# A change to a kernel

A Trainium2 kernel in raw Bass. Each change is traced through the code before it is run; then its result is given, and at the end why.

## The inputs

From the reference program:

~~~python
D_MODEL = 1024
BATCH = 1
SEQ = 256
DEPTH = 1
DEC_BATCH = 8
DEC_SEQ = 4
PAST_LEN = 2048
PAGE_SIZE = 128
D_MIX = D_MODEL
W_RWKV = D_MIX // 2
N_R = 64
H_R = W_RWKV // N_R
LORA_W = D_MODEL // 16
LORA_A = D_MODEL // 16
LORA_G = D_MODEL // 8
R_PROJ = 3 * W_RWKV + LORA_W + LORA_A + LORA_G
GN_EPS = 64e-5
W_GDN = D_MIX - W_RWKV
D_G = 128
H_G = W_GDN // D_G
GDN_CONV_DIM = 3 * W_GDN
CONV_W = 4
G_PROJ = GDN_CONV_DIM + W_GDN + 2 * H_G
P_TOT = R_PROJ + G_PROJ
GDN_CHUNK = 64
N_MEM = 256
H_X = 4
D_X = D_MODEL // H_X
N_EXPERTS = 32
TOP_K = 4
D_FF = D_MODEL
SWIGLU_LIMIT = 7.0
SWIGLU_ALPHA = 1.702
MOE_BLOCK = 128
RMS_EPS = 1e-6
kernel_name = 'hymba_rwkv7_gdn_memx_moe_step'
F32 = jnp.float32
~~~

The reference program's inputs, by name, type and shape:

~~~text
x_prompt: float32 [1, 256, 1024]
x_sample: float32 [8, 4, 1024]
mem_prompt: float32 [1, 256, 1024]
state_rwkv: float32 [1, 8, 8, 64, 64]
state_rwkv_shift: float32 [1, 8, 1792]
state_gdn: float32 [1, 8, 4, 128, 128]
state_gdn_conv: float32 [1, 8, 3, 1536]
cache_mem_k: float32 [1, 8, 256, 4, 256]
cache_mem_v: float32 [1, 8, 256, 4, 256]
norm_mix: float32 [1, 1024]
w_in: float32 [1, 1024, 3848]
mu_shift: float32 [1, 1792]
w0: float32 [1, 512]
w2_decay: float32 [1, 64, 512]
a0: float32 [1, 512]
a2_iclr: float32 [1, 64, 512]
g2_gate: float32 [1, 128, 512]
k_k: float32 [1, 512]
k_a: float32 [1, 512]
r_k: float32 [1, 8, 64]
lnx_w: float32 [1, 512]
lnx_b: float32 [1, 512]
conv_w: float32 [1, 4, 1536]
a_log: float32 [1, 4]
dt_bias: float32 [1, 4]
gdn_norm_w: float32 [1, 128]
w_out: float32 [1, 1024, 1024]
norm_cross: float32 [1, 1024]
norm_mem: float32 [1, 1024]
wq_x: float32 [1, 1024, 1024]
wk_x: float32 [1, 1024, 1024]
wv_x: float32 [1, 1024, 1024]
wo_x: float32 [1, 1024, 1024]
norm_ffn: float32 [1, 1024]
router_w: float32 [1, 1024, 32]
router_b: float32 [1, 32]
w1_e: float32 [1, 32, 1024, 2048]
b1_e: float32 [1, 32, 2048]
w2_e: float32 [1, 32, 1024, 1024]
b2_e: float32 [1, 32, 1024]
final_norm: float32 [1024]
~~~

## The kernel

This version passes the check below. Parts that the changes do not touch are left out, as marked.

~~~python
import math
from contextlib import ExitStack
import concourse.bass as bass
from concourse import mybir
F32 = mybir.dt.float32
I32 = mybir.dt.int32
ALU = mybir.AluOpType
ACT = mybir.ActivationFunctionType
AXX = mybir.AxisListType.X
P = 128
D = 1024
KC = D // P
TP, NB, TS = 256, 8, 4
NS = NB * TS
T = TP + NS
TILES = [(0, P), (P, P), (TP, NS)]
HR, NR = 8, 64
HG, DG = 4, 128
PAIRS = HR * NR // P
R_PROJ = 3 * HR * NR + 256
# ... lines 21 to 26 left out
CR = 64
# ... lines 28 to 31 left out
HX, DX = 4, 256
# ... lines 33 to 39 left out
class Count:
    def __init__(self, sem):
        self.sem, self.n = sem, 0
# ... lines 43 to 46 left out
    def step(self, eng, ins):
        self.inc(ins)
        eng.wait_ge(self.sem, self.n)
# ... lines 50 to 55 left out
def semaphores(nc, st, prefix):
    made = []
    def make(name):
        made.append(nc.alloc_semaphore(f"{prefix}_{name}"))
# ... lines 60 to 66 left out
        def sb(st, name, shape, dt=F32, side="left"):
            return st.enter_context(nc.sbuf_tensor(name, shape, dt, side=side))
        ps = outer.enter_context(nc.psum_tensor("ps", [P, 8, 512], F32))
        ident = sb(outer, "ident", [P, P])
# ... lines 71 to 82 left out
class Ahead:
    def __init__(self, nc, a, outer, sb):
        self.nc, self.a, self.outer, self.sb = nc, a, outer, sb
    def start(self):
        sem = semaphores(self.nc, self.outer, "ah")
# ... lines 88 to 90 left out
        self.wa = self.sb(self.outer, "wa", [P, KC, D], side="right")
    def half(self, sp, dst, name, done, j):
        v = self.a[name][0].rearrange("(c p) n -> p c n", c=KC)
        cols = slice(512 * j, 512 * j + 512)
        sp.dma_start(dst[:, :, cols], v[:, :, cols]).then_inc(done[j], 16)
# ... lines 96 to 98 left out
    def whole(self, sp, dst, name, done):
        sp.dma_start(dst[:, :, :], self.a[name][0].rearrange("(p c) n -> p c n", c=KC)).then_inc(done, 16)
# ... lines 101 to 121 left out
    st = ExitStack()
# ... lines 123 to 135 left out
def mix_heads(nc, a, out, ahead, sb, ps, ident, ones, x, g8, eps, m, st):
    m.lvl = sb(st, "lvl", [P, 7, P])
    m.tri = sb(st, "tri", [P, P])
    m.tr64 = sb(st, "tr64", [P, 2, P])
    m.tr4 = sb(st, "tr4", [P, 2, P])
    m.stri = sb(st, "stri", [P, P])
    m.head64 = sb(st, "head64", [P, P])
# ... lines 143 to 151 stand in the diff
    m.bv = sb(st, "bv", [P, PAIRS, T])
    m.plast = sb(st, "plast", [P, PAIRS, NCR + NB])
    m.be = sb(st, "be", [P, NCR * PAIRS, CR])
    m.ka = sb(st, "ka", [P, NCR * PAIRS, CR])
    m.ar = sb(st, "ar", [P, NCR * PAIRS, 2, CR])
    m.rs = sb(st, "rs", [P, 16 * 2 * NS])
    m.be_s, m.ka_s = (m.rs[:, 256 * j:256 * j + 256].rearrange("p (q j t) -> p q j t", q=2, j=2) for j in range(2))
    m.ar_s = m.rs[:, 512:1024].rearrange("p (q i j t) -> p q i j t", q=2, i=2, j=2)
# ... lines 160 to 167 left out
    m.rowc_out, m.state_out, m.sst_out, m.last_out = (keep(n) for n in ("rowc_out", "state_out", "sst_out", "last_out"))
    m.last_r = m.rs[:, 512:512 + PAIRS * NR].rearrange("p (q v) -> p q v", q=PAIRS)
    m.hTm = sb(st, "hTm", [P, KC, NM])
    states = st.enter_context(ExitStack())
    m.stage_in, m.sst_in = (semaphores(nc, states, "st")(n) for n in ("stage_in", "sst_in"))
    m.kv = MemoryKV(nc, a, out, sb(st, "wkv", [P, MemoryKV.NW, KC, DX]), keep, ident, ps, m.hTm, *kv_views(m.kvb))
    m.stage_c = sb(states, "stage_c", [P, PAIRS, NB, NR], side="right")
# ... lines 175 to 180 left out
        m.mst = sb(states, "mst", [P, PAIRS, NB, NR], side="right")
# ... lines 182 to 190 left out
class Piece:
    def __init__(self, kind, i, group, at, n):
        self.kind, self.i, self.group, self.at, self.n = kind, i, group, at, n
# ... lines 194 to 197 left out
        at = 0
        for kind, i, w in tiles:
# ... lines 200 to 210 left out
def front(nc, a, out, sb, ps, ident, ones, x, g8, eps, m):
    with ExitStack() as st:
        sem = semaphores(nc, st, "in")
        lvl, tri, tr64, tr4, stri, head64, blk4, bm4 = m.lvl, m.tri, m.tr64, m.tr4, m.stri, m.head64, m.blk4, m.bm4
# ... lines 215 to 221 left out
        row = rc[0:1 + NB, 0:R_PROJ]
# ... lines 223 to 255 left out
        wl = sb(st, "wl", [P, 3, HR * NR])
        rkc = sb(st, "rkc", [P, PAIRS])
        v_s = sb(st, "v_s", [P, 2, 2, 2 * NS])
# ... lines 259 to 265 stand in the diff
                                   for part in (m.kvb, rw3) for j in range(3))
        cv = m.kvb[:, 0:C_TILES * WC].rearrange("p (i w) -> p i w", i=C_TILES)
        th = [rw3[:, j * HG * WC:(j + 1) * HG * WC].rearrange("p (i w) -> p i w", i=HG) for j in range(2)]
# ... lines 269 to 278 left out
        th_ready, z_done, z_t, wl_ready = (sem(n) for n in ("th", "z", "z_t", "wl"))
# ... lines 280 to 285 left out
        th_v, sq, sqd, gss, groot, inv_ok, spread, n_ok, zth = (
            sem(n) for n in ("th_v", "gsq", "sqd", "gss", "groot", "inv_ok", "spread", "n_ok", "zth"))
# ... lines 288 to 290 left out
        with nc.Block() as block:
            @block.sync
            def _(sp):
# ... lines 294 to 301 left out
                rows = [("mu_shift", V_MU, 14), ("a0", V_A0, 4), ("k_k", V_KK, 4), ("k_a", V_KA, 4),
# ... lines 303 to 324 left out
                for g in range(NG, len(cols)):
                    sp.wait_ge(prj, 1 + max(t for t, q in enumerate(seq) if q.group == g - NG))
                    load_w(sp, g)
                    if 10 <= g < 10 + PAIRS:
                        p = g - 10
                        sp.wait_ge(mixed, 14)
                        for h in range(2):
                            for i in range(2):
                                for j in range(2):
                                    to, at = (slice(NR * h + NS * q, NR * h + NS * q + NS) for q in (j, i))
                                    src = xv[at, p, 0:TP].rearrange("d (c j t) -> d j c t", c=NCR, j=2)[:, j]
                                    sp.dma_start(v_sw[to, :, p, NS * i:NS * i + NS], src).then_inc(vs_in, 16)
                sp.wait_ge(moved, 1)
                sp.dma_start(out[3][0], row[0:1, :]).then_inc(stored, 16)
                sp.dma_start(out[9][0], row[1:1 + NB, :]).then_inc(stored, 16)
                sp.wait_ge(prj, 1 + max(t for t, q in enumerate(seq) if q.group == 13))
                for p in range(PAIRS):
                    for at, head, rows, cols_ in state_squares(p):
                        sp.dma_start(m.stage_c[at, p, :, rows],
                                     a["state_rwkv"][0, :, head, rows, cols_].rearrange("b v k -> v b k")).then_inc(
                            m.stage_in, 16)
                sp.wait_ge(prj, 1 + max(t for t, q in enumerate(seq) if q.group == 14))
# ... lines 347 to 349 left out
            def _(pool):
# ... lines 351 to 403 left out
            def _(pe):
# ... lines 405 to 539 left out
                def spread_norms(g):
# ... lines 541 to 543 left out
                    for i in range(HG):
                        r = slice(NS * i, NS * i + NS)
                        ins = nc.tensor.matmul(ps[:, 1 + i, 0:WV], first[r, g, :], nrm[r, g, 0:WV], start=True, stop=True,
                                               tile_position=(NS * i, 0))
# ... lines 548 to 595 left out
            def _(act):
# ... lines 597 to 646 left out
                for t in range(len(seq)):
# ... lines 648 to 682 left out
                    elif t == 14:
                        act.wait_ge(cs_done, 5)
                        v = ps[:, 4, 0:256].rearrange("p (q j t) -> p q j t", q=4, j=2)
                        for dst, j, s in ((px, 0, 1.0), (pc, 1, 1.0), (pi, 1, -1.0)):
                            nc.scalar.activation(dst[:, :, TP:], v[:, :, j, :], ACT.Exp, scale=s).then_inc(p_ready, 1)
# ... lines 688 to 751 left out
            def _(dve):
# ... lines 753 to 782 left out
                def normalise(g, dst, tiles):
                    dve.wait_ge(spread, g + 1)
                    src, by = two(cv[:, tiles, :]), two(ps[:, 1:5, 0:WC])
                    to = dst[:, :, 0:TP], dst[:, :, TP:].rearrange("p h (b u) -> p h b u", b=NB)
                    for j in range(2):
                        ins = nc.vector.tensor_tensor(to[j], src[j], by[j], ALU.mult)
                    ins.then_inc(n_ok, 1)
# ... lines 790 to 854 left out
                for p in pairs:
                    ins = nc.vector.tensor_scalar(tmp[:, p, :], av[:, p, :], 1.0, vec[:, V_KA + p:V_KA + p + 1],
                                                  ALU.subtract, ALU.mult)
# ... lines 858 to 865 left out
                for t in range(10, 14):
                    mix(t)
                    if t < 12:
                        i = t - 10
                        dve.wait_ge(mem_root, i + 1)
                        d.step(dve, nc.vector.reciprocal(stat[:, i, 2:3], stat[:, i, 1:2]))
                        nc.vector.tensor_scalar(memx[:, i, :], memx[:, i, :], stat[:, i, 2:3], None,
# ... lines 873 to 883 stand in the diff
                products((("ar", 0, px, kk), ("be", 0, av, pi), ("ar", 1, pc, xr)))
                nc.vector.tensor_copy(m.plast[:, :, 0:NCR], pc[:, :, CR - 1:TP:CR])
                nc.vector.tensor_copy(m.plast[:, :, NCR:], pc[:, :, TP + TS - 1::TS])
                dve.wait_ge(mixed, 14)
                for p, b in enumerate((5, 0, 1, 2)):
# ... lines 889 to 922 left out
                nc.vector.tensor_tensor(sc[:, S_KT, :], sc[:, S_GL, :], sc[:, S_GC, :], ALU.subtract).then_inc(gm_ok, 1)
# ... lines 924 to 947 left out
                for k, tiles in enumerate((slice(0, 3), slice(3, 4))):
# ... lines 949 to 954 left out
def state_squares(p):
    for h in range(2):
        for i in range(2):
            for j in range(2):
                rows, cols_ = (slice(NS * q, NS * q + NS) for q in (j, i))
                yield slice(NR * h + NS * i, NR * h + NS * i + NS), 2 * p + h, rows, cols_
def over(ap, n, at=1):
    v = ap.unsqueeze(at)
    shape = list(v.shape)
# ... lines 964 to 977 stand in the diff
        n_done, n_ok, p_done, p_ok, q_done = (sem(n) for n in ("n_done", "n_ok", "p_done", "p_ok", "q_done"))
        row = (2, 0, 1)
        steps = [(lv, g) for lv in range(1, LV) for g in row]
        order = [(kind, lv, g) for lv in range(1, LV) for kind in "XZ" for g in row]
# ... lines 982 to 1046 stand in the diff
            ins.then_inc(done, 1)
        def levels(pe, kv_kept):
            for i, (kind, lv, g) in enumerate(order):
                if i >= 8:
                    k8, l8, g8 = order[i - 8]
                    pe.wait_ge(emptied[k8][g8], l8)
                elif i == 7:
# ... lines 1054 to 1077 stand in the diff
        self.tg_ok = tg_ok
        self.ready = [(z_ok[g], LV - 1) for g in range(2)]
class MemoryKV:
    NW = 2
    def __init__(self, nc, a, a_out, w, sem, ident, ps, hTm, kT, vtm):
        self.nc, self.ident, self.ps, self.hTm, self.kT, self.vtm = nc, ident, ps, hTm, kT, vtm
        self.w = w
        self.w_in = [sem(f"kv_in{j}") for j in range(self.NW)]
        self.summed, self.kept = sem("kv_sum"), sem("kv_kept")
        self.stored = [sem(f"kv_out{j}") for j in range(2)]
        self.k_out = a_out[6][0, 0].rearrange("(i p) h d -> p i h d", p=P)
        self.v_out = a_out[7][0, 0].rearrange("(i p) h d -> p i (h d)", p=P)
        self.src = [a[n][0].rearrange("(p c) n -> p c n", c=KC) for n in ("wk_x", "wv_x")]
        self.stages = [q for j in range(HX) for q in (("k", j), ("turn", j))] + [("v", j) for j in range(HX)]
        self.other = {("turn", 0): 3, ("turn", 1): 1, ("v", 1): 5}
    def at(self, kind, j):
        return self.stages.index((kind, j))
# ... lines 1095 to 1108 left out
        before = [s for s in self.stages[:self.at(kind, j)] if self.bank(s) == self.bank((kind, j))]
# ... lines 1110 to 1112 left out
    def second_half(self, pe, kind, j):
        self.part(pe, kind, j, 1).then_inc(self.summed, 1)
# ... lines 1115 to 1117 left out
    def bank(self, stage):
# ... lines 1119 to 1126 left out
    def turn(self, pe, j):
        pe.wait_ge(self.kept, self.at("turn", j))
        for u in range(2):
            for i in range(2):
                n = 2 * j + u
                ins = self.nc.tensor.transpose(self.ps[:, self.bank(("turn", j)), DX * u + P * i:DX * u + P * i + P],
                                               self.k_tm[:, j % 2, i, P * u:P * u + P], self.ident[:])
        ins.then_inc(self.summed, 1)
    def take(self, act, kind, j):
        act.wait_ge(self.summed, self.at(kind, j) + 1)
        src = self.ps[:, self.bank((kind, j)), :]
        if kind == "turn":
            ins = self.nc.scalar.copy(self.kT[:, 2 * j:2 * j + 2, :].rearrange("p n m -> p (n m)"), src)
        else:
            if kind == "k" and j >= 2:
                act.wait_ge(self.stored[j % 2], 16 * (j // 2))
            dst = self.k_tm[:, j % 2] if kind == "k" else self.vtm[:, :, DX * j:DX * j + DX]
            ins = self.nc.scalar.copy(dst, src.rearrange("p (i n) -> p i n", i=2))
        ins.then_inc(self.kept, 1)
def sample_step(nc, a, out, st, room, rows, ps, ident, ones, m):
    sem = semaphores(nc, st, "sa")
    kv, sst, mst, stage = m.kv, m.sst, m.mst, m.stage_c
    mb = room.take(2, 2, P)
    mk = room.take(2, 2, P)
    gmx = room.take(2, P)
# ... lines 1152 to 1156 left out
    tinv, ati = (room.take(3, P) for _ in range(2))
# ... lines 1158 to 1175 left out
    made, masked, in_ok, ct_ok, t_done, t_ok, x_done, x_ok, z_done, z_ok = (
        sem(n) for n in ("made", "masked", "si", "ct", "t", "t_ok", "x", "x_ok", "z", "z_ok"))
    kept, picked, back = sem("kept"), sem("picked"), sem("back")
    r_ok, r0_ok, zg_ok, vm_ok, small, ug_ok, un_ok, ym, um_ok, ugm_ok = (
        sem(n) for n in ("r", "r0", "zg", "vm", "small", "ug", "un", "ym", "um", "ugm"))
# ... lines 1181 to 1200 left out
    def fills(pool):
# ... lines 1202 to 1207 left out
        nc.gpsimd.tensor_tensor(sct[:, :, :], ati[:, :, :], over(m.lvl[:, 1, :], 3), ALU.mult).then_inc(ct_ok, 1)
        pool.wait_ge(ct_ok, 1)
    def products(pe):
# ... lines 1211 to 1233 left out
        pe.wait_ge(t_ok, 1)
# ... lines 1235 to 1240 left out
        ins.then_inc(z_done, 1)
# ... lines 1242 to 1244 left out
        pe.wait_ge(z_ok, 1)
# ... lines 1246 to 1248 left out
        pe.wait_ge(kv.kept, kv.at("turn", 0) + 1)
# ... lines 1250 to 1260 left out
        pe.wait_ge(rows.drop_ok, 2)
# ... lines 1262 to 1314 left out
    def updates(dve):
# ... lines 1316 to 1318 left out
        for q, dst in enumerate((mb, mk)):
            dve.wait_ge(mm, q + 1)
            nc.vector.tensor_tensor(dst[:, :, :, :].rearrange("p q j t -> p q (j t)"),
                                    ps[:, q, :].rearrange("p (q n) -> p q n", q=2),
                                    over(m.tr4[:, :, :].rearrange("p j t -> p (j t)"), 2), ALU.mult).then_inc(tm_ok, 1)
# ... lines 1324 to 1335 left out
        nc.vector.tensor_copy(ati[:, 0, :], gmx[:, 0, :]).then_inc(made, 1)
        dve.wait_ge(made, 1)
        dch.step(dve, nc.vector.tensor_tensor(tinv[:, :, :], ati[:, :, :], over(m.lvl[:, 0, :], 3), ALU.mult))
        nc.vector.tensor_tensor(tinv[:, :, :], over(ident[:], 3), tinv[:, :, :], ALU.subtract).then_inc(in_ok, 1)
# ... lines 1340 to 1350 left out
        dve.wait_ge(z_done, 1)
        nc.vector.tensor_tensor(tinv[:, :, :], tinv[:, :, :],
                                ps[:, 7, 0:3 * P].rearrange("p (u t) -> p u t", u=3), ALU.subtract).then_inc(z_ok, 1)
# ... lines 1354 to 1386 left out
        for p, b in enumerate((0, 1, 5, 7)):
            dve.wait_ge(upd, p + 1)
            nc.vector.tensor_tensor(mst[:, p].rearrange("p b v -> p (b v)"), ps[:, b, :],
                                    mst[:, p].rearrange("p b v -> p (b v)"), ALU.add).then_inc(upd_ok, 1)
# ... lines 1391 to 1393 left out
        for h in range(HG):
            if h == HG - 1:
                dve.wait_ge(upd_ok, 5)
                for p in range(PAIRS):
                    nc.vector.transpose(stage[:, p].rearrange("p b k -> p (b k)"),
                                        mst[:, p].rearrange("p b v -> p (b v)")).then_inc(back, 1)
# ... lines 1400 to 1406 left out
    def copies(act):
# ... lines 1408 to 1410 left out
        nc.scalar.copy(stt[:, :, :].rearrange("p u t -> p (u t)"), ps[:, 7, 0:3 * P]).then_inc(t_ok, 1)
        kv.take(act, "k", 0)
        act.wait_ge(x_done, 1)
        nc.scalar.copy(sxt[:, :, :].rearrange("p u t -> p (u t)"), ps[:, 3, 0:3 * P]).then_inc(x_ok, 1)
# ... lines 1415 to 1430 left out
    s.stores, s.fills, s.products, s.updates, s.copies = stores, fills, products, updates, copies
    s.gst_ok, s.back, s.picked, s.mm = gst_ok, back, picked, mm
    return s
class DecayRows:
    def __init__(self, nc, ps, ones, m, sem):
        NG = 2 * HG
# ... lines 1437 to 1440 left out
        gb_ok, row_done, drop_ok, pow_ok, late, mask_ok = (sem(n) for n in ("gb", "row", "drop", "pow", "late", "mask"))
# ... lines 1442 to 1450 left out
        def sums(pe):
            for i in range(2):
# ... lines 1453 to 1456 left out
                ins.then_inc(row_done, 1)
        def drops(dve):
            dve.wait_ge(m.rowc_out, 32)
            for i in range(2):
                dve.wait_ge(row_done, i + 1)
# ... lines 1462 to 1484 left out
        self.gb_ok, self.row_done, self.drop_ok, self.mask_ok, self.pair = gb_ok, row_done, drop_ok, mask_ok, pair
class Room:
    def __init__(self, ap):
        self.ap, self.at = ap, 0
    def take(self, *shape):
        n = math.prod(shape)
        v = self.ap[:, self.at:self.at + n]
        self.at += n
        if len(shape) == 1:
            return v
        axes = "abc"[:len(shape)]
        return v.rearrange(f"p ({' '.join(axes)}) -> p {' '.join(axes)}", **dict(zip(axes[1:], shape[1:])))
def states_and_chunks(nc, a, out, sb, ps, ident, ones, m):
    with ExitStack() as st:
        sem = semaphores(nc, st, "pc")
        area = sb(st, "area", [P, 7584])
        rows = DecayRows(nc, ps, ones, m, sem)
        s = sample_step(nc, a, out, st, Room(area[:, :]), rows, ps, ident, ones, m)
# ... lines 1503 to 1505 left out
            nc.release_semaphore(old)
        def clear(pool):
            for old in cleared:
# ... lines 1509 to 1515 stand in the diff
                        for j in range(2))
        tinv = sst_flat[:, 0:NU * CR].rearrange("p (u t) -> p u t", u=NU)
        tinvg = sst_flat[:, NU * CR:NU * CR + NG * P].rearrange("p (u t) -> p u t", u=NG)
        mk = yt_flat[:, 0:NU * P].rearrange("p (u j t) -> p u j t", u=NU, j=2)
# ... lines 1520 to 1526 stand in the diff
                 + [("mb", c) for c in range(2, NCR)] + [("mk", c) for c in range(NCR)]
                 + [(w, i) for w in ("bt", "at") for i in range(2)])
        by_act = [q for q in order if q[0] in ("kt", "vt", "bt", "at")]
        by_dve = [q for q in order if q not in by_act]
        turns = (4, 0, 1, 5, 7, 6, 2, 3)
        bank = {q: turns[i % 8] for i, q in enumerate(order)}
        free = {0: (s.gst_ok, 2), 1: (s.gst_ok, 2), 5: (s.gst_ok, 3), 7: (s.gst_ok, 3), 2: (s.gst_ok, 4), 3: (s.gst_ok, 4),
                6: (m.kv.kept, 1 + m.kv.at("turn", HX - 1))}
        def store_states(sp):
            for p in range(PAIRS):
                sp.wait_ge(s.back, p + 1)
                for at, head, rows, cols_ in state_squares(p):
                    sp.dma_start(out[8][0, :, head, rows, cols_].rearrange("b v k -> v b k"),
                                 m.stage_c[at, p, :, rows]).then_inc(m.state_out, 16)
        def products(pe):
            for i, q in enumerate(order):
                if i >= 8:
                    old = order[i - 8]
                    if old in by_act:
                        pe.wait_ge(a_done, by_act.index(old) + 1)
                    else:
                        pe.wait_ge(v_done, by_dve.index(old) + 1)
# ... lines 1549 to 1577 left out
            pe.wait_ge(v_done, 1 + by_dve.index([q for q in order if bank[q] == 6][-1]))
            m.kv.product(pe, "v", 0)
            pe.wait_ge(v_done, len(by_dve))
            pe.wait_ge(a_done, len(by_act))
        def mask_products(dve):
            dve.wait_ge(s.back, PAIRS)
            for q in by_dve:
                dve.wait_ge(pe_done, order.index(q) + 1)
                b = ps[:, bank[q], :]
                if q[0] == "gm":
                    dve.wait_ge(rows.mask_ok, 2)
                    u = 4 * q[1] + 2 * q[2]
                    nc.vector.tensor_tensor(gmx[:, u:u + 2].rearrange("p u j t -> p (u j t)"), b, rows.pair(u),
                                            ALU.mult).then_inc(v_done, 1)
                else:
                    u = PAIRS * q[1]
                    dst = mb if q[0] == "mb" else mk
                    nc.vector.tensor_tensor(dst[:, u:u + PAIRS], b.rearrange("p (u j t) -> p u j t", u=PAIRS, j=2),
                                            over(m.tr64h[:, :, :], PAIRS), ALU.mult).then_inc(v_done, 1)
            dve.wait_ge(m.sst_out, 16 * HG)
            dve.wait_ge(v_done, len(by_dve))
            inv.starts(dve)
        def keep_turns(act):
            def turn(q):
                act.wait_ge(pe_done, order.index(q) + 1)
                b = ps[:, bank[q], :]
                for h in range(HG):
                    u = 4 * q[1] + h
                    if q[0] == "kt":
                        ins = nc.scalar.activation(kt[:, u, :], b[:, P * h:P * h + P], ACT.Copy,
                                                   scale=m.sc[:, S_KT, u:u + 1])
                    elif q[0] == "vt":
                        ins = nc.scalar.copy(vt[:, u, :], b[:, P * h:P * h + P])
                if q[0] in ("bt", "at"):
                    dst = be_tm if q[0] == "bt" else ka_tm
                    ins = nc.scalar.copy(dst[:, 8 * q[1]:8 * q[1] + 8, :].rearrange("p u d -> p (u d)"), b)
                ins.then_inc(a_done, 1)
            for q in by_act[:4]:
                turn(q)
            act.wait_ge(m.sst_out, 16 * HG)
            for q in by_act[4:]:
                turn(q)
# ... lines 1620 to 1628 stand in the diff
        ms = be_flat[:, 0:512].rearrange("p (i q v) -> p i q v", i=2, q=PAIRS)
        ss = m.rs[:, 0:HG * DG].rearrange("p (h v) -> p h v", h=HG)
        rr, un = (be_flat[:, at:at + 256].rearrange("p (q v) -> p q v", q=PAIRS) for at in (512, 768))
# ... lines 1632 to 1638 left out
        def each(w, sem_):
            for j in range(HG):
                prods = w(j)
                for k, (dst, lhs, rhs) in enumerate(prods):
                    ins = nc.tensor.matmul(dst, lhs, rhs, start=(k == 0), stop=(k == len(prods) - 1))
# ... lines 1644 to 1666 left out
        def scan_my(pe, c):
# ... lines 1668 to 1673 left out
            each_head(lambda p: ([(ps[:, 2, cols[p]], m.ar[:, u0 + p, 1, :], ms[:, c % 2, p, :])] if c else []) + [
                (ps[:, 2, cols[p]], mk[:, u0 + p, 1, :], m.v_c[:, u0 + p, :]),
                (ps[:, 2, cols[p]], mb[:, u0 + p, 1, :], un[:, p, :])], y_done)
# ... lines 1677 to 1685 left out
        def new_rr(act, c):
            act.wait_ge(r_done, c + 1)
            nc.scalar.copy(flat(rr), ps[:, 0, 0:256]).then_inc(r_ok, 1)
        with nc.Block() as block:
            @block.sync
            def _(sp):
# ... lines 1692 to 1697 stand in the diff
            def _(pool):
                s.fills(pool)
                clear(pool)
# ... lines 1701 to 1708 stand in the diff
                products(pe)
                inv.levels(pe, (m.kv.kept, 1 + m.kv.at("v", 0)))
                scan_r(0)
                inv.join_p(pe)
                for ready in inv.ready:
                    pe.wait_ge(*ready)
                scan_u(pe, 0)
                inv.join_q(pe)
                scan_my(pe, 0)
                pe.wait_ge(inv.tg_ok, 1)
# ... lines 1719 to 1751 left out
            def _(act):
# ... lines 1753 to 1757 left out
                for c in range(NCR):
# ... lines 1759 to 1766 left out
                    if c == 1:
                        act.wait_ge(o_done, 1)
                        nc.scalar.copy(flat(m.y_g[:, 0:4, :]), ps[:, 7, :]).then_inc(o_ok, 1)
                    act.wait_ge(y_done, c + 1)
                    nc.scalar.copy(flat(m.y_r[:, PAIRS * c:PAIRS * c + PAIRS, :]), ps[:, 2, 0:256]).then_inc(y_ok, 1)
# ... lines 1772 to 1774 left out
            def _(dve):
# ... lines 1776 to 1815 left out
def read_out(nc, out, sb, ps, ident, eps, m, ahead):
    with ExitStack() as st:
        sem = semaphores(nc, st, "ro")
# ... lines 1819 to 1827 left out
        with nc.Block() as block:
            @block.sync
            def _(sp):
                sp.dma_start(out[2][0, 0].rearrange("(q h) v k -> (h v) q k", h=2), m.last_r).then_inc(m.last_out, 16)
                ahead.half(sp, ahead.wa, "w_out", ahead.out_in, 0)
# ... lines 1833 to 1839 stand in the diff
            @block.gpsimd
            def _(pool):
                nc.gpsimd.memset(ye[:, :, :], 0.0).then_inc(zeroed, 1)
                zero_dead(nc, st)
            @block.scalar
            def _(act):
# ... lines 1846 to 1848 left out
                m.kv.take(act, "v", 1)
# ... lines 1850 to 1852 left out
                m.kv.take(act, "v", 2)
            @block.vector
            def _(dve):
                d.step(dve, nc.vector.tensor_reduce(mom[:, 0, :], y[:, :, :], AXX, ALU.add))
# ... lines 1857 to 1859 left out
                nc.vector.tensor_reduce(mom[:, 1, :], sqr, AXX, ALU.add).then_inc(v_ok, 1)
                dve.wait_ge(v_ok, 1)
                d.step(dve, nc.vector.tensor_tensor(sqg, g[:, :, :], g[:, :, :], ALU.mult))
                nc.vector.tensor_reduce(mom[:, 3, 0:9], sqg, AXX, ALU.add).then_inc(v_ok, 1)
# ... lines 1864 to 1866 left out
                nc.vector.tensor_tensor(y[:, 0:16, :], y[:, 0:16, :], over(mom[:, 2, 0:16], NR, 2), ALU.mult).then_inc(
# ... lines 1868 to 1875 left out
                nc.vector.tensor_tensor(g[:, :, :], g[:, :, :], over(mom[:, 3, 0:9], DG, 2), ALU.mult).then_inc(gok, 1)
# ... lines 1877 to 1901 left out
            def _(pe):
# ... lines 1903 to 1925 left out
def attention(nc, a, out, ahead, sb, ps, ident, ones, x, g8, stat, eps, m):
    with ExitStack() as st:
        sem = semaphores(nc, st, "at")
        oT = ahead.oT = sb(ahead.outer, "oT", [P, KC, T])
        with ExitStack() as s0:
# ... lines 1931 to 1940 left out
            with ExitStack() as s1:
# ... lines 1942 to 1946 left out
                by_dve = KC // 2
# ... lines 1948 to 1955 left out
                with nc.Block() as block:
                    @block.gpsimd
                    def _(pool):
# ... lines 1959 to 1962 left out
                    def _(sp):
# ... lines 1964 to 1973 left out
                    def _(pe):
# ... lines 1975 to 1982 left out
                        def turn(i):
                            n = TILES[i][1]
                            for c in range(KC):
                                nc.tensor.transpose(turned_at(i, c), x[:n, i, c::KC], ident[:n, :n]).then_inc(turned[i], 1)
                        prompt(0)
                        prompt(1)
                        for c in range(KC):
                            for j in range(4):
                                ins = nc.tensor.matmul(ps[NS * j:NS * j + NS, 4, 0:DX], yT[:, c, TP:T],
                                                       wout[:, c, DX * j:DX * j + DX], start=(c == 0), stop=(c == KC - 1),
                                                       tile_position=(0, NS * j))
# ... lines 1994 to 2031 left out
                    def _(act):
# ... lines 2033 to 2067 left out
                    def _(dve):
# ... lines 2069 to 2103 left out
                        for g in range(4):
                            dve.wait_ge(q_kept, 5 + g)
                            for k in range(4):
                                for r in range(2):
                                    to = qm[NS * g:NS * g + NS, 4 * r:4 * r + 4, :, k, 16 * r:16 * r + 16].rearrange(
# ... lines 2109 to 2116 left out
class Attend:
    def __init__(self, nc, sb, st, ps, ident, qT, kT, v, oT, rstd, hT, qm, cache, q_sum, q_kept):
        sem = semaphores(nc, st, "ax")
# ... lines 2120 to 2126 left out
        s_done, mx_ok, e_ok, n_ok, p_turned, t_ok, o_done, d = (
# ... lines 2128 to 2143 left out
        def tensor(pe):
# ... lines 2145 to 2193 left out
            for b in range(NB):
                vb, w = cache.v_at(b)
                pe.wait_ge(*w)
                for mt in range(2):
                    for h in range(HX):
                        r = slice(NS * h, NS * h + NS)
                        ins = nc.tensor.matmul(ps[r, 2, 0:DX], pm[:, mt, b, r], vb[:, mt, DX * h:DX * h + DX],
                                               start=(b == 0 and mt == 0), stop=(b == NB - 1 and mt == 1),
                                               tile_position=(0, NS * h))
# ... lines 2203 to 2274 left out
class Cache:
    def __init__(self, nc, a, sb, st, wb):
        sem = semaphores(nc, st, "ca")
        self.nc = nc
        own = sb(st, "kvc", [P, 9, 2 * D])
        self.slots = [own[:, j] for j in range(9)] + [wb[:, 2 * j:2 * j + 2, :].rearrange("p i n -> p (i n)")
                                                      for j in range(4)]
        self.first_in, self.late_in = ([sem(f"{n}_in{j}") for j in range(4)] for n in ("first", "late"))
        self.k_turned, self.q_ok = sem("k_turned"), sem("q_ok")
        self.kd = a["cache_mem_k"][0].rearrange("b (m q) (e f) (j u) -> b f j m (q e) u", m=NS, f=2, j=2)
        self.vd = a["cache_mem_v"][0].rearrange("b (i p) h d -> b p i (h d)", p=P)
# ... lines 2286 to 2304 left out
CAP = 64
# ... lines 2306 to 2314 left out
def experts(nc, a, out, ahead, sb, ps, ident, ones, x, g8, stat, eps):
    with ExitStack() as st:
        sem = semaphores(nc, st, "mo")
# ... lines 2318 to 2351 left out
        th_ok, at_ok, y_ok = (sem(n) for n in ("th_ok", "at_ok", "y_ok"))
# ... lines 2353 to 2363 left out
        whole = {0: x[:, 0, :], 1: x[:, 1, :], 2: xs}
# ... lines 2365 to 2405 left out
        def gather_samples(c, b):
            for j in range(4):
                r, m = slice(NS * j, NS * j + NS), CAP * (j % 2)
                ins = nc.tensor.matmul(ps[m:m + CAP, b + j // 2, 0:4 * CAP], hs[r, c, :],
                                       sel[r, 2].rearrange("p e t -> p (e t)"), start=False, stop=True,
                                       tile_position=(NS * j, m))
# ... lines 2412 to 2571 left out
                    def step(ins):
                        pool_c.step(pool, ins)
# ... lines 2574 to 2594 left out
                    def turn(i):
                        n = TILES[i][1]
                        for c in range(KC):
                            nc.tensor.transpose(turned_at(i, c), x[:n, i, c::KC], ident[:n, :n]).then_inc(turned[i], 1)
# ... lines 2599 to 3202 left out
    arrays, ins, outs = {}, {}, []
# ... lines 3204 to 3206 left out
        ins[name] = nc.dram_tensor(f"in_{name}_dram", arr.shape, _mybir.dt.from_np(arr.dtype),
                                   kind="ExternalInput").ap()
# ... lines 3209 to 3213 left out
~~~

## The check

Each version is built for the chip and then run in the instruction-level simulator with its race detector on. The run must end, and the outputs must be finite and agree with the reference within bounds. A version can fail by a data race, a semaphore race, a deadlock, NaN or inf, wrong values, a read of memory that it has not written, or a refusal by the build. The simulator fills memory that was never written with NaN and refuses most reads of bytes that still belong to an earlier tile.

## Change 1, to the kernel above

~~~diff
--- before.py
+++ after.py
@@ -143,9 +143,10 @@
     m.blk4 = sb(st, "blk4", [P, P])
     m.bm4 = sb(st, "bm4", [P, 4, NB])
     m.bmask = sb(st, "bmask", [P, NB])
-    m.lv64 = sb(st, "lv64", [P, 6, NR])
+    m.lv32 = sb(st, "lv32", [P, 5, NS])
     m.tr64h = sb(st, "tr64h", [P, 2, NR])
-    m.id64 = sb(st, "id64", [P, NR])
+    m.id32 = sb(st, "id32", [P, NS])
+    m.half = sb(st, "half", [P, 2])
     m.vec = sb(st, "vec", [P, V_ROWS])
     m.zt = sb(st, "zt", [P, HG, T])
     m.gate = sb(st, "gate", [P, PAIRS, T])
@@ -259,7 +260,7 @@
         cwh = sb(st, "cwh", [P, 48])
         gm = sb(st, "gm", [P, HG * NB])
         nrm = sb(st, "nrm", [P, 2, WC])
-        once = sb(st, "once", [P, NS])
+        once = m.id32
         first = sb(st, "first", [P, 2, P])
         rw3 = sb(st, "rw3", [P, 3 * PAIRS * T])
         pc, px, pi, av, kk, tmp = (part[:, j * PAIRS * T:(j + 1) * PAIRS * T].rearrange("p (q t) -> p q t", q=PAIRS)
@@ -873,11 +874,14 @@
                                                 ALU.mult).then_inc(mem_h, 1)
                 dve.wait_ge(masks.sem, masks.n)
                 nc.vector.tensor_reduce(m.bmask[:], bm4[:, :, :].rearrange("p m b -> p b m"), AXX, ALU.add)
+                d.step(dve, nc.vector.tensor_tensor(m.half[:, 0:1], lvl[:, 5, NS:NS + 1], lvl[:, 5, NR + NS:NR + NS + 1],
+                                                    ALU.add))
+                nc.vector.tensor_scalar(m.half[:, 1:2], m.half[:, 0:1], -1.0, 1.0, ALU.mult, ALU.add)
+                for lv in range(5):
+                    nc.vector.tensor_reduce(m.lv32[:, lv, :], lvl[:, lv, :].rearrange("p (j t) -> p t j", j=4), AXX, ALU.add)
                 for h in range(2):
                     r = slice(NR * h, NR * h + NR)
-                    nc.vector.tensor_copy(m.lv64[r, :, :], lvl[r, 0:6, r])
                     nc.vector.tensor_copy(m.tr64h[r, :, :], tr64[r, :, r])
-                    nc.vector.tensor_copy(m.id64[r, :], ident[r, r])
                 dve.wait_ge(k_ok, 1)
                 dve.wait_ge(p_ready, 3 * 4 + 3)
                 dve.wait_ge(z.sem, 4)
@@ -964,14 +968,16 @@
     shape[at] = n
     return v.broadcast_to(shape)
 class Inversion:
-    def __init__(self, nc, ps, ident, m, sem, flats, own, mb, gmx, tinv, tinvg):
-        NGR, U, LV = 3, 8, 6
+    def __init__(self, nc, ps, ident, m, sem, room, gone, mb, gmx, tinv, tinvg):
+        NGR, U, LV, W = 3, 8, 6, 32
         low, high = slice(0, NR), slice(NR, P)
-        ct, tt, xt = [flats[4], flats[5], own[0]], own[1:4], flats[0:3]
-        ct, tt, xt, (gd, tg) = ([v.rearrange("p (u t) -> p u t", u=U) for v in w] for w in (ct, tt, xt, own[4:6]))
-        at = [mb[:, 0:U, 0, :], mb[:, U:2 * U, 0, :], gd]
-        tr = [tinv[:, 0:U, :], tinv[:, U:2 * U, :], tg]
+        quarter = [slice(W * i, W * i + W) for i in range(4)]
+        at, tt, tr, ct = ([room.take(U, W) for _ in range(NGR)] for _ in range(4))
+        xt = [gone.take(U, W) for _ in range(NGR)]
+        joined = Room(room.ap[:, room.at - 2 * U * W:room.at]).take(U, NR)
+        upper, lower = m.half[:, 0:1], m.half[:, 1:2]
         gd_ok, cut, init, c_ok, tg_ok = sem("gd"), sem("cut"), sem("init"), sem("c_ok"), sem("tg_ok")
+        left_ok, at_ok = sem("left"), sem("at_ok")
         t_ok = [sem(f"t_ok{g}") for g in range(NGR)]
         x_done, x_ok = [sem(f"x_done{g}") for g in range(NGR)], [sem(f"x_ok{g}") for g in range(NGR)]
         z_done, z_ok = [sem(f"z_done{g}") for g in range(NGR)], [sem(f"z_ok{g}") for g in range(NGR)]
@@ -982,65 +988,85 @@
         emptied = {"X": x_ok, "Z": z_ok}
         bank = {q: (i + 7) % 8 for i, q in enumerate(order)}
         n_bank, p_bank, q_bank = (bank[q] for q in (("X", LV - 1, 2), ("Z", LV - 2, 1), ("Z", LV - 2, 0)))
-        def blocks(ap):
-            return ap.rearrange("p (u t) -> p u t", u=U)
+        def blocks(b):
+            return ps[:, b, :].rearrange("p (u t) -> p u t", u=U)
         def out_of(q):
-            return blocks(ps[:, bank[q], :])
-        def begin_cuts(pool, mb_ok, rows_done):
-            for k, (lv, g) in enumerate(steps):
+            return ps[:, bank[q], 0:U * W].rearrange("p (u t) -> p u t", u=U)
+        def across(g, i, u):
+            at_ = W * (1 - i % 2)
+            if g < 2:
+                return mb[quarter[i], U * g + u, 0, at_:at_ + W]
+            at_ += NR * (i // 2)
+            return gmx[quarter[i], u, 0, at_:at_ + W]
+        def begin_cuts(pool):
+            for k, (lv, g) in enumerate(steps[:-NGR]):
                 if lv > 1:
                     pool.wait_ge(x_done[g], lv - 1)
                 elif g == 2:
-                    pool.wait_ge(gd_ok, 2)
+                    pool.wait_ge(gd_ok, 4)
                 else:
-                    pool.wait_ge(*mb_ok[g])
-                    pool.wait_ge(*rows_done)
+                    pool.wait_ge(at_ok, g + 1)
                 if k:
                     pool.wait_ge(c_ok, k)
-                nc.gpsimd.tensor_tensor(ct[g], at[g], over(m.lv64[:, lv, :], U), ALU.mult).then_inc(c_ok, 1)
+                nc.gpsimd.tensor_tensor(ct[g], at[g], over(m.lv32[:, lv, :], U), ALU.mult).then_inc(c_ok, 1)
         def turn(g):
-            nc.vector.transpose(tt[g], tr[g]).then_inc(t_ok[g], 1)
+            nc.vector.transpose(tt[g].rearrange("p u t -> p (u t)"), tr[g].rearrange("p u t -> p (u t)")).then_inc(t_ok[g], 1)
         def starts(dve):
-            for g in range(NGR + 2):
-                if g < NGR:
-                    if g == 2:
-                        dve.wait_ge(gd_ok, 2)
-                    nc.vector.tensor_tensor(tr[g], at[g], over(m.lv64[:, 0, :], U), ALU.mult).then_inc(cut, 1)
-                if 1 <= g <= NGR:
-                    dve.wait_ge(cut, g)
-                    nc.vector.tensor_tensor(tr[g - 1], over(m.id64[:, :], U), tr[g - 1], ALU.subtract).then_inc(init, 1)
-                if g >= 2:
-                    dve.wait_ge(init, g - 1)
-                    turn(g - 2)
+            for g in range(2):
+                nc.vector.tensor_scalar(at[g], mb[:, U * g:U * g + U, 0, 0:W], upper, None, ALU.mult).then_inc(left_ok, 1)
+            for g in range(2):
+                dve.wait_ge(left_ok, g + 1)
+                nc.vector.scalar_tensor_tensor(at[g], mb[:, U * g:U * g + U, 0, W:2 * W], lower, at[g], ALU.mult,
+                                               ALU.add).then_inc(at_ok, 1)
+            for g in range(NGR):
+                if g < 2:
+                    dve.wait_ge(at_ok, g + 1)
+                else:
+                    dve.wait_ge(gd_ok, 4)
+                nc.vector.tensor_tensor(tr[g], at[g], over(m.lv32[:, 0, :], U), ALU.mult).then_inc(cut, 1)
+            for g in range(NGR):
+                dve.wait_ge(cut, g + 1)
+                nc.vector.tensor_tensor(tr[g], over(m.id32[:, :], U), tr[g], ALU.subtract).then_inc(init, 1)
+            for g in range(NGR):
+                dve.wait_ge(init, g + 1)
+                turn(g)
             nc.vector.memset(tinvg[high, :, low], 0.0)
+        def whole(g):
+            if g < 2:
+                return [(slice(0, P), tinv[:, U * g:U * g + U, :])]
+            return [(r, tinvg[r, :, r]) for r in (low, high)]
         def subtract(dve):
             for lv, g in steps:
-                dve.wait_ge(z_done[g], lv)
-                nc.vector.tensor_tensor(tr[g], tr[g], out_of(("Z", lv, g)), ALU.subtract).then_inc(z_ok[g], 1)
                 if lv < LV - 1:
+                    dve.wait_ge(z_done[g], lv)
+                    nc.vector.tensor_tensor(tr[g], tr[g], out_of(("Z", lv, g)), ALU.subtract).then_inc(z_ok[g], 1)
                     dve.wait_ge(z_ok[g], lv)
                     turn(g)
-            dve.wait_ge(z_ok[2], LV - 1)
-            nc.vector.tensor_copy(tinvg[low, :, low], tg[low])
-            nc.vector.tensor_copy(tinvg[high, :, high], tg[high])
+            for g in row:
+                for r, dst in whole(g):
+                    nc.vector.tensor_scalar(dst[:, :, 0:W], tr[g][r], upper[r], None, ALU.mult)
+            for g in row:
+                dve.wait_ge(z_done[g], LV - 1)
+                for r, dst in whole(g):
+                    ins = nc.vector.scalar_tensor_tensor(dst[:, :, W:2 * W], tr[g][r], lower[r], out_of(("Z", LV - 1, g))[r],
+                                                         ALU.mult, ALU.subtract)
+                ins.then_inc(z_ok[g], 1)
         def last_block(dve):
             dve.wait_ge(q_done, 1)
-            nc.vector.tensor_scalar(tinvg[low, :, high], blocks(ps[:, q_bank, :])[low], -1.0, None,
-                                    ALU.mult).then_inc(tg_ok, 1)
+            nc.vector.tensor_scalar(tinvg[low, :, high], blocks(q_bank)[low], -1.0, None, ALU.mult).then_inc(tg_ok, 1)
         def diagonal(act):
-            nc.scalar.copy(gd[low], gmx[low, :, 0, low]).then_inc(gd_ok, 1)
-            nc.scalar.copy(gd[high], gmx[high, :, 0, high]).then_inc(gd_ok, 1)
+            for r in quarter:
+                nc.scalar.copy(at[2][r], gmx[r, :, 0, r]).then_inc(gd_ok, 1)
         def copies(act):
-            act.wait_ge(m.state_out, 16 * 8 * PAIRS)
             for kind, lv, g in order:
                 if kind == "X":
                     act.wait_ge(x_done[g], lv)
                     nc.scalar.copy(xt[g], out_of((kind, lv, g))).then_inc(x_ok[g], 1)
             act.wait_ge(n_done, 1)
-            nc.scalar.copy(tt[2][low], blocks(ps[:, n_bank, :])[low]).then_inc(n_ok, 1)
+            nc.scalar.copy(joined[low], blocks(n_bank)[low]).then_inc(n_ok, 1)
         def copy_p(act):
             act.wait_ge(p_done, 1)
-            nc.scalar.copy(xt[2][high], blocks(ps[:, p_bank, :])[high]).then_inc(p_ok, 1)
+            nc.scalar.copy(joined[high], blocks(p_bank)[high]).then_inc(p_ok, 1)
         def join(dst, lhs, rhs, done):
             for u in range(U):
                 ins = nc.tensor.matmul(dst[:, u, :], lhs(u), rhs(u), start=True, stop=True)
@@ -1054,24 +1080,30 @@
                     pe.wait_ge(*kv_kept)
                 if kind == "X":
                     pe.wait_ge(t_ok[g], lv)
-                    pe.wait_ge(c_ok, steps.index((lv, g)) + 1)
+                    if lv < LV - 1:
+                        pe.wait_ge(c_ok, steps.index((lv, g)) + 1)
                 else:
                     pe.wait_ge(x_ok[g], lv)
                 if i == len(order) - 1:
                     pe.wait_ge(z_ok[2], LV - 1)
-                    join(blocks(ps[:, n_bank, :])[low], lambda u: tg[low, u, :], lambda u: ident[low, low], n_done)
+                    join(blocks(n_bank)[low], lambda u: tinvg[low, u, low], lambda u: ident[low, low], n_done)
                 dst = out_of((kind, lv, g))
                 for u in range(U):
-                    for r in (low, high):
-                        lhs, rhs = {"X": (ct[g][r, u, :], tt[g][r, u, :]), "Z": (xt[g][r, u, :], tr[g][r, u, :])}[kind]
-                        ins = nc.tensor.matmul(dst[r, u, :], lhs, rhs, start=True, stop=True)
+                    for b, r in enumerate(quarter):
+                        to = b if lv < LV - 1 else b ^ 1
+                        if kind == "Z":
+                            lhs, rhs = xt[g][r, u, :], tr[g][r, u, :]
+                        else:
+                            lhs, rhs = ct[g][r, u, :] if lv < LV - 1 else across(g, b, u), tt[g][r, u, :]
+                        ins = nc.tensor.matmul(dst[quarter[to], u, :], lhs, rhs, start=True, stop=True,
+                                               tile_position=(W * b, W * to))
                 ins.then_inc({"X": x_done, "Z": z_done}[kind][g], 1)
         def join_p(pe):
             pe.wait_ge(n_ok, 1)
-            join(blocks(ps[:, p_bank, :])[high], lambda u: gmx[low, u, 0, high], lambda u: tt[2][low, u, :], p_done)
+            join(blocks(p_bank)[high], lambda u: gmx[low, u, 0, high], lambda u: joined[low, u, :], p_done)
         def join_q(pe):
             pe.wait_ge(p_ok, 1)
-            join(blocks(ps[:, q_bank, :])[low], lambda u: xt[2][high, u, :], lambda u: tg[high, u, :], q_done)
+            join(blocks(q_bank)[low], lambda u: joined[high, u, :], lambda u: tinvg[high, u, high], q_done)
         self.begin_cuts, self.starts, self.subtract, self.last_block = begin_cuts, starts, subtract, last_block
         self.diagonal, self.copies, self.copy_p = diagonal, copies, copy_p
         self.levels, self.join_p, self.join_q = levels, join_p, join_q
@@ -1509,7 +1541,7 @@
                 nc.gpsimd.sem_clear(old)
         NU, NG = NCR * PAIRS, 2 * HG
         sst_flat = m.sst[:, :, :, :].rearrange("p h b v -> p (h b v)")
-        mst_flat, stage_flat = (t[:, :, :, :].rearrange("p q b v -> p (q b v)") for t in (m.mst, m.stage_c))
+        mst_flat = m.mst[:, :, :, :].rearrange("p q b v -> p (q b v)")
         yt_flat = m.yT[:, :, :].rearrange("p c t -> p (c t)")
         mb = mst_flat.rearrange("p (u j t) -> p u j t", u=NU, j=2)
         be_tm, ka_tm = (sst_flat[:, NU * (P + NR * j):NU * (P + NR * j + NR)].rearrange("p (u d) -> p u d", u=NU)
@@ -1520,7 +1552,6 @@
         kt, vt = (area[:, NG * P * j:NG * P * j + NG * P].rearrange("p (u t) -> p u t", u=NG) for j in range(2))
         gmx = area[:, 2304:2304 + 2 * NG * P].rearrange("p (u j t) -> p u j t", u=NG, j=2)
         heads = [slice(NR * h, NR * h + NR) for h in range(2)]
-        work = area[:, 4352:4352 + 6 * 512]
         pe_done, v_done, a_done = (sem(n) for n in ("pe", "v_done", "a_done"))
         order = ([("kt", 0), ("kt", 1), ("vt", 0), ("vt", 1)] + [("mb", c) for c in range(2)]
                  + [("gm", i, h) for i in range(2) for h in range(2)]
@@ -1620,9 +1651,7 @@
             act.wait_ge(v_done, 1 + by_dve.index(("gm", 1, 1)))
             inv.diagonal(act)
             m.kv.take(act, "v", 0)
-        flats = ([stage_flat[:, 512 * j:512 * j + 512] for j in range(4)]
-                 + [m.rs[:, 512 * j:512 * j + 512] for j in range(2)])
-        inv = Inversion(nc, ps, ident, m, sem, flats, [work[:, 512 * j:512 * j + 512] for j in range(6)], mb, gmx, tinv,
+        inv = Inversion(nc, ps, ident, m, sem, Room(area[:, 4352:4352 + 12 * 256]), Room(m.rs[:, :]), mb, gmx, tinv,
                         tinvg)
         be_flat, ka_flat = (t[:, :, :].rearrange("p u t -> p (u t)") for t in (m.be, m.ka))
         gv_flat = m.gv[:, :, :].rearrange("p h t -> p (h t)")
@@ -1692,6 +1721,7 @@
                 s.stores(sp)
                 store_states(sp)
                 m.kv.load(sp, 6)
+                sp.wait_ge(m.state_out, 16 * 8 * PAIRS)
                 sp.wait_ge(s_ok, 2)
                 sp.dma_start(out[4][0, 0].rearrange("h k v -> k h v"), ss).then_inc(m.last_out, 16)
             @block.gpsimd
@@ -1701,8 +1731,7 @@
                 pool.wait_ge(s.mm, 2)
                 pool.wait_ge(s.picked, 3)
                 rows.spread(pool)
-                inv.begin_cuts(pool, [(v_done, 1 + by_dve.index(("mb", 2 * g + 1))) for g in range(2)],
-                               (rows.row_done, 2))
+                inv.begin_cuts(pool)
             @block.tensor
             def _(pe):
                 s.products(pe)
@@ -1833,7 +1862,6 @@
                 m.kv.load(sp, 7)
                 ahead.half(sp, ahead.wa, "w_out", ahead.out_in, 1)
                 sp.wait_ge(m.last_out, 32)
-                sp.wait_ge(m.state_out, 16 * 8 * PAIRS)
                 sp.wait_ge(m.rowc_out, 32)
                 for s in m.kv.stored:
                     sp.wait_ge(s, 16 * HX // 2)
~~~

### Trace

1. Hunks in order.
 - `mix_heads`: `lv64` [P,6,64] and `id64` [P,64] go; `lv32` [P,5,32], `id32` [P,32] and `half` [P,2] come. That is 448 floats out and 194 in.
 - `front`: `once` becomes `m.id32`, so one 32-float tile leaves that scope. The DVE fills `half` and `lv32`.
 - `Inversion`: 32-wide blocks in `area[4352:7424]` and `m.rs`; semaphores `left`, `at_ok`; last level rewritten; tile positions (32b, 32to).
 - `states_and_chunks`: `stage_flat` and `work` go; `begin_cuts` loses its arguments; SP waits for `state_out`.
 - `read_out`: the `state_out` wait goes.

2. Do the new masks have the right orientation? `mb` is be against ar, rows s and columns t, and `join_p` reads `gmx[low, u, 0, high]`, so the nonzero part is s < t. Levels mask `at` itself, so level 5 is nonzero at s in the first 32 of a 64 block and t in the second. Column 32 is then 1 on partitions 0–31 and column 96 on 64–95. `half[:,0]` is 1 on quarters 0 and 2, and `half[:,1]` is 1 on 1 and 3. The second is made from the first after `d.step`, which waits. Levels 0–4 lie inside 32-blocks, so the sum over j gives the 32-wide mask. The DVE reads all this after `masks.n`.

3. Is `id32` the identity modulo 32? Its writer, as `once`, is in left-out lines. The shape [P, NS] and name fit a one-hot row per partition in each quarter; the printed lines do not contradict it. It remains an unseen point.

4. Room sizes. Twelve takes of 8·32 = 256 make 3072, ending at 7424 of 7584. at: 4352–5120, tt: 5120–5888, tr: 5888–6656, ct: 6656–7424. `joined` is the last 512 floats, ct[1] and ct[2], as [8,64]. `m.rs` has 1024 floats and xt uses 768.

5. Can an early write hit live sample data in `area`? The earliest is Act's `diagonal` at 4864–5120. It follows `v_done` for gm(1,1). The DVE reached that after `s.back` = 4 and after `pe_done`, which PE, completing in order, gives after its sample products. The gm mask also waits `rows.mask_ok` 2, so the decay rows have passed. Pool's first ct write follows `gd_ok` 4, later still, and the DVE writes come after all masks.

6. The removed `(rows.row_done, 2)` guarded Pool's writes into `m.rs`. Now Act writes there, as xt, after `x_done`. PE reaches its first X after `products`, hence after the sample products, and the gm masks already depended on the rows. `ss` and `last_r` share `m.rs`; the scans come behind `levels` on PE, whose Z matmuls are the last xt readers. The printed lines order this on PE.

7. `stage_c` is no longer inversion space, so Act needs no `state_out`. The stores still read `stage_c` when its scope ends; SP's new wait for 16·8·4 inside the same Block covers that, making the later wait redundant.

8. DVE start. `at[g]` = columns 0:32 × upper, then + columns 32:64 × lower in place after `left_ok` g+1, giving the diagonal block on each quarter. g=2 comes from four Act copies, `gd_ok` 4. Cut, init and turn each wait on their own count. The transpose of [P,256] works on 32×32 blocks, exactly one per quarter and u.

9. Levels. k=0 is (1, g=2): Pool waits `gd_ok` 4; k=1 and 2 wait `at_ok` 1 and 2. Pool runs 12 steps, so `c_ok` ends at 12, and PE asks at most 12 for level 4, none at level 5. `t_ok[g]`: 1 from start plus 4 from levels 1–4 gives 5, what X at level 5 needs. ct is rewritten after `x_done[g]` lv−1, xt after an X that waited on a turn behind `z_done`. Those reuse hazards are covered.

10. Middle trip, lv=3: X = ct^T·tt in quarter b, Z = xt^T·tr in quarter b, tr −= Z. Each bank × quadrant is written by one row tile only, so the row-tile rule for PSUM, which the Trainium skill measures per bank and quadrant, is kept. lhs and rhs share quarter b, and the tile position matches both starts.

11. Last level, is the swap right? For b even, `across` is the upper-right block; X lands in quarter b+1 as (R_u·At)^T. Z from quarter b+1 uses xt there and tr of the lower block, giving R_u·At·R_l, sent to quarter b. For b odd `across` is the masked lower-left block, zero, so X in the even quarter is 0 and Z in the odd quarter is 0. Then columns 32:64 are tr·lower − Z: −R_u·At·R_l above, R_l below. Columns 0:32 are tr·upper: R_u above, 0 below. This is the inverse. For g=2, `across` adds 64·(i//2); the partition slices low and high agree with tr, half and the PSUM slice.

12. Counts at the end: `z_ok[g]` is 4 from `subtract` plus 1, so `ready` at 5 holds. The earlier unmarked writes to tinv are on the same in-order DVE, as with `normalise`'s two writes and one increment. PE at i=29 waits `z_ok[2]` 5; its Z is i=27 and the DVE handles row (2,0,1), so no cycle forms.

13. Banks. X(5,2) is i=24, bank 7, read before Z(5,2); Z(4,1) is bank 6 and Z(4,0) bank 5, emptied before the level-5 turns. Level 5 uses 7,0,1,2,3,4. So joins go to free banks. `joined` overwrites ct after `n_done`, behind every X that read ct.

14. Two more semaphores: the total cannot be formed from the printed lines, though old ones are released. SBUF falls.

15. Weighing: no fault follows. The riskiest access is Act's and Pool's earlier use of `area`, closed by `act.wait_ge(v_done, 1 + by_dve.index(("gm", 1, 1)))` behind `dve.wait_ge(s.back, PAIRS)`. The left-out writer of `once` is the main remaining doubt. The forecast is that it passes.

Verdict before the run: it passes the check (chance of passing: 80 in 100).

### Result

The version passed the check. It also gave the right result on a Trainium2 chip.

## Why change 1 passed

A near version failed with a data race:

~~~text
RaceCondition: Single-core race (core 0)
WRITE(wa) without proper synchronization with prior op READ(stage_c) that updates mx_state_out to 16, but this WRITE only waited on mx_state_out >= 0. Both are SDMA packets (numbered per (queue, engine) ring, over the whole run, in the order their producers registered them): prior is packets on HWDGE queue of SP (qSPDynamicHW) engines 0,1,2,3,4,5,6,7,8,9,10,11,12,13,14,15 (#127 on engine 0); current is packets on HWDGE queue of SP (qSPDynamicHW) engines 0,1,2,3,4,5,6,7,8,9,10,11,12,13,14,15 (#162 on engine 0): the two DMAs spray these bytes over their engines differently (or the simulator does [cut]
[cut]
~~~

From that version to this one:

~~~diff
--- before.py
+++ after.py
@@ -1722,4 +1722,5 @@
                 store_states(sp)
                 m.kv.load(sp, 6)
+                sp.wait_ge(m.state_out, 16 * 8 * PAIRS)
                 sp.wait_ge(s_ok, 2)
                 sp.dma_start(out[4][0, 0].rearrange("h k v -> k h v"), ss).then_inc(m.last_out, 16)
@@ -1862,5 +1863,4 @@
                 ahead.half(sp, ahead.wa, "w_out", ahead.out_in, 1)
                 sp.wait_ge(m.last_out, 32)
-                sp.wait_ge(m.state_out, 16 * 8 * PAIRS)
                 sp.wait_ge(m.rowc_out, 32)
                 for s in m.kv.stored:
~~~

It most easily breaks where the bytes of `stage_c` pass to `wa`. `store_states` issues 32 DMAs that read `stage_c`, each adding 16 to `m.state_out`, 512 in all. Later `ahead.half(sp, ahead.wa, "w_out", ahead.out_in, 0)` in `read_out` writes `wa`, a right-side tile that, as the message shows, shares bytes with the right-side `stage_c`.

Before the change, `copies` began with `act.wait_ge(m.state_out, 16 * 8 * PAIRS)`, because `xt` lay in `stage_flat`. That Act wait, inside the Block before `read_out`, likely also ordered the load of `wa`. The change moves `xt` to `m.rs` and drops the wait, so `sp.wait_ge(m.state_out, 16 * 8 * PAIRS)` after `m.kv.load(sp, 6)` must take over.

In the near version the only such wait stood after both `ahead.half` calls. Its run reports WRITE(wa) against READ(stage_c), having waited only on `mx_state_out >= 0`. Which half wrote is not named.

Both DMAs sit on SP's queue. The Trainium skill's DMA page says nothing orders DMAs across the 16 engines and that the completion semaphore is the ordering available; the message adds that the two spray the bytes differently. The rule comes from both.

The trace in hindsight. The forecast was right. Step 7 decided it: "SP's new wait for 16·8·4 inside the same Block covers that". The count is 32 DMAs of 16, so 512, and the line is the one the near version lacked there. The step did not name `wa` as the next writer, nor that Act's removed wait had likely protected it, and step 15 ranked an access to `area` as riskier.

Step 3 rested on the left-out writer of `once`, step 14 on a semaphore total that could not be formed, and step 12 partly on `normalise` doing the same. The pass settles the first two for this build. For step 12 the chip's right result is one run in its favour.

To carry over. When a change moves a buffer and drops a semaphore wait with it, list every later writer of the old bytes, tiles of later scopes included, and check that a completion wait for the outstanding DMA reads, or something else that proves them complete, stands before each such write, even on the same DMA queue, unless that write is itself a DMA and each byte's read and later write fall on one ring, that is one queue of one DMA engine.
